# A change to a kernel

A Trainium2 kernel in Tile. Each change is traced through the code before it is run; then its result is given, and at the end why.

## The inputs

From the reference program:

~~~python
D_MODEL = 1024
BATCH = 1
SEQ = 256
DEPTH = 2
GRID_W = 64
CTX_LEN = 256
N_EVEN = (DEPTH + 1) // 2
N_ODD = DEPTH // 2
EPS = 1e-6
ROPE_BASE = 10000.0
CHUNK = 128
Q_BLOCK = 128
RET_HEADS = 8
RET_DK = 64
RET_DV = 64
RET_WIDTH = RET_HEADS * RET_DV
SSD_HEADS = 8
SSD_HEADDIM = 64
SSD_INNER = SSD_HEADS * SSD_HEADDIM
SSD_GROUPS = 2
SSD_STATE = 128
SSD_CONV = 5
CONV_CH = SSD_INNER + 2 * SSD_GROUPS * SSD_STATE
IN0_SPLITS = [RET_WIDTH, 2 * RET_WIDTH, 3 * RET_WIDTH, 4 * RET_WIDTH, 4 * RET_WIDTH + SSD_INNER, 4 * RET_WIDTH + SSD_INNER + CONV_CH]
IN0_WIDTH = 4 * RET_WIDTH + SSD_INNER + CONV_CH + 2 * SSD_HEADS
MIX0_WIDTH = RET_WIDTH + SSD_INNER
MLA_HEADS = 16
QK_NOPE = 64
QK_ROPE = 32
V_HEAD = 64
KV_RANK = 256
Q_RANK = 768
IN1_WIDTH = Q_RANK + KV_RANK + QK_ROPE
MLA_WIDTH = MLA_HEADS * V_HEAD
_FF_CEIL = -(-8 * D_MODEL // 3)
D_FF = -(-_FF_CEIL // 256) * 256
kernel_name = 'hybrid_retention_ssd_mla_prefix_dit'
~~~

The reference program's inputs, by name, type and shape:

~~~text
x: float32 [1, 256, 1024]
c: float32 [1, 1024]
ctx: float32 [1, 256, 1024]
c_ctx: float32 [1024]
w_ada: float32 [2, 1024, 6144]
b_ada: float32 [2, 6144]
w_ffn_gate: float32 [2, 1024, 2816]
w_ffn_up: float32 [2, 1024, 2816]
w_ffn_down: float32 [2, 2816, 1024]
ret_ssd_w_in: float32 [1, 1024, 3600]
ssd_conv_w: float32 [1, 5, 1024]
ssd_conv_b: float32 [1, 1024]
ssd_dt_bias: float32 [1, 2, 8]
ssd_a_log: float32 [1, 2, 8]
ssd_d: float32 [1, 8]
ssd_norm_w: float32 [1, 512]
ret_decay_logit: float32 [1, 2, 8]
ret_gn_w: float32 [1, 512]
ret_ssd_w_out: float32 [1, 1024, 1024]
mla_w_in: float32 [1, 1024, 1056]
mla_q_norm_w: float32 [1, 768]
mla_w_uq: float32 [1, 768, 1536]
mla_kv_norm_w: float32 [1, 256]
mla_w_ukv: float32 [1, 256, 2048]
mla_w_out: float32 [1, 1024, 1024]
final_norm_w: float32 [1024]
~~~

## The kernel

This version passes the check below. Parts that the changes do not touch are left out, as marked.

~~~python
from contextlib import ExitStack
from collections import deque
import numpy as np
import concourse.bass as bass
import concourse.tile as tile
from concourse import mybir
from concourse._compat import with_exitstack
F32 = mybir.dt.float32
F32R = mybir.dt.float32r
I32 = mybir.dt.int32
AF = mybir.ActivationFunctionType
ALU = mybir.AluOpType
AX = mybir.AxisListType
PSUM = bass.MemoryType.PSUM
EPS = 1e-6
NHEAP = 75
LA = 4
LD = 2
PVD = 1
F1 = 3
AS = 1
F2 = 6
MS = {mybir.EngineType.PE}
NRAW = 4
CTX = (0, 256)
LAT = (256, 512)
PC, PBA, PCW, PCB, PGN, PSN, PD, PDT, PAL, PDL, PQN, PKN, PFN = 0, 16, 112, 152, 160, 164, 168, 172, 188, 204, 220, 226, 228
PID, PS2, PS8 = 236, 364, 366
NPRM = 374
CPM, CPR, CEB, CLO = 0, 128, 256, 258
NCST = 386
MAGIC = 0x5F3759DF
class Feed:
    def __init__(self, nc, rawp, tile):
        self.nc, self.rawp, self.tile = nc, rawp, tile
        self.loads, self.units = [], []
        self.raw, self.parts = {}, {}
        self.nl = self.ns = self.nu = 0
        self.last = {}
    def add(self, ap, parts):
        li, c = len(self.loads), 0
        self.loads.append((ap, sum(parts)))
        for n in parts:
            self.last[li] = len(self.units)
            self.units.append((li, c, n))
            c += n
    def load_to(self, li):
        while self.nl <= min(li, len(self.loads) - 1):
            ap, n = self.loads[self.nl]
            t = self.rawp.tile([128, 2112], F32, tag="raw", name="raw")
            self.nc.sync.dma_start(out=t[:, 0:n], in_=ap)
            self.raw[self.nl] = t
            self.nl += 1
    def split_to(self, u, eng=None):
        while self.ns <= min(u, len(self.units) - 1):
# ... lines 56 to 58 left out
            hi, lo = self.tile("wh", F32R), self.tile("wl", F32R)
# ... lines 60 to 66 left out
    def get(self, la):
        u = self.nu
        self.nu += 1
        self.split_to(u + la)
        return self.parts.pop(u)
@with_exitstack
def hybrid_kernel(ctx, tc, xin, prm_in, cst_in, ph_in, wad0, wadr, wad, wv, win0, win, wo0, wgu, wdn, wi1, wukv, wuq, wo1, out, dbg=None):
    nc = tc.nc
    PE, DVE, ACT, POOL = nc.tensor, nc.vector, nc.scalar, nc.gpsimd
    dbg = dbg or {}
    CSE, GSE = DVE, DVE
    cpool = ctx.enter_context(tc.tile_pool(name="cpool", bufs=1))
    small = ctx.enter_context(tc.tile_pool(name="small", bufs=24))
    rawp = ctx.enter_context(tc.tile_pool(name="rawp", bufs=NRAW))
    heap = ctx.enter_context(tc.tile_pool(name="heap", bufs=NHEAP))
    dram = ctx.enter_context(tc.tile_pool(name="dram", bufs=1, space=bass.MemoryType.DRAM))
    psp = ctx.enter_context(tc.tile_pool(name="psp", bufs=8, space=PSUM))
    def T(nm, dt=F32):
        return heap.tile([128, 528], dt, tag="t", name=nm)[:, 0:512]
    def B(nm):
        return psp.tile([128, 512], F32, tag="b", name=nm)
    def S(nm, n=96, dt=F32):
        return small.tile([128, 96], dt, tag="s", name=nm)[:, 0:n]
    def dump(name, src, rows=128):
        if name in dbg:
            nc.sync.dma_start(out=dbg[name], in_=src)
    prm = cpool.tile([128, NPRM], F32, tag="prm", name="prm")
    cst = cpool.tile([128, NCST], F32, tag="cst", name="cst")
    ones = cpool.tile([128, 128], F32, tag="ones", name="ones")
    ident = prm[:, PID:PID + 128]
    feed = Feed(nc, rawp, lambda nm, dt: heap.tile([128, 528], dt, tag="t", name=nm))
# ... lines 98 to 106 left out
    def add_ffn(i):
        for half in range(2):
            for m in range(11):
                feed.add(wgu[i, half * 11 + m], K8 * 2)
            for m in range(8):
                feed.add(wdn[i, half * 8 + m], [512, 512, 384])
# ... lines 113 to 122 left out
    add_ffn(1)
    def split(x, nm, cols=(0, 512)):
        c0, c1 = cols
        hi, lo = T(nm + "h", F32R), T(nm + "l", F32R)
        ACT.copy(hi[:, c0:c1], x[:, c0:c1])
        DVE.tensor_tensor(lo[:, c0:c1], x[:, c0:c1], hi[:, c0:c1].bitcast(F32), op=ALU.subtract)
        return hi, lo
    def mm3(ps, wh, wl, xh, xl, first, last):
        PE.matmul(ps, wh, xh, start=first, stop=False)
        PE.matmul(ps, wh, xl, start=False, stop=False)
        PE.matmul(ps, wl, xh, start=False, stop=last)
    def gemm(x, nk, cols=(0, 512)):
        c0, c1 = cols
        ps = B("g")
        for k in range(nk):
            if k % 4 == 0:
                wh, wl = feed.get(LA)
            xh, xl = x[k]
            w = slice((k % 4) * 128, (k % 4 + 1) * 128)
            mm3(ps[:, c0:c1], wh[:, w], wl[:, w], xh[:, c0:c1], xl[:, c0:c1], k == 0, k == nk - 1)
        return ps
    def gemm_group(x, nk, n_t, cols=(0, 512), on_k=None):
        cols = cols if isinstance(cols, list) else [cols] * n_t
        w = [[feed.get(0) for _ in range((nk + 3) // 4)] for _ in range(n_t)]
        pss = [B("g") for _ in range(n_t)]
        for k in range(nk):
            if on_k:
                on_k(k)
            if k == nk - 1:
                feed.split_to(feed.nu - 1 + LA)
            xh, xl = x[k]
            s = slice((k % 4) * 128, (k % 4 + 1) * 128)
            for n, ps in enumerate(pss):
                c0, c1 = cols[n]
                wh, wl = w[n][k // 4]
                mm3(ps[:, c0:c1], wh[:, s], wl[:, s], xh[:, c0:c1], xl[:, c0:c1], k == 0, k == nk - 1)
        return pss
    def rsqrt(x, n):
        i = S("ri", n, I32)
        DVE.tensor_scalar(out=i, in0=x.bitcast(I32), scalar1=1, scalar2=None, op0=ALU.logical_shift_right)
        r = S("rj", n, I32)
        DVE.tensor_scalar(out=r, in0=i, scalar1=-1, scalar2=MAGIC, op0=ALU.mult, op1=ALU.add)
        r = r.bitcast(F32)
        for a, b, c in ((0.5, None, -1.5), (0.375 ** 0.5, -1.25 / 0.375 ** 0.5, 1.875)):
            t, r2 = S("rt", n), S("rr", n)
            DVE.scalar_tensor_tensor(out=t, in0=r, scalar=a if b else -a, in1=r, op0=ALU.mult, op1=ALU.mult)
            DVE.tensor_tensor(t, t, x, op=ALU.mult)
            if b:
                DVE.scalar_tensor_tensor(out=t, in0=t, scalar=b, in1=t, op0=ALU.add, op1=ALU.mult)
            DVE.scalar_tensor_tensor(out=r2, in0=t, scalar=abs(c), in1=r, op0=ALU.add, op1=ALU.mult)
            r = r2
        return r
    def softplus(x, n):
        na, e, d, s, z, t, m = (S("sp%d" % i, n) for i in range(7))
        DVE.scalar_tensor_tensor(out=na, in0=x, scalar=-1.0, in1=x, op0=ALU.mult, op1=ALU.min)
        ACT.activation(e, na, AF.Exp)
        DVE.tensor_scalar(out=d, in0=e, scalar1=2.0, scalar2=None, op0=ALU.add)
        DVE.reciprocal(d, d)
        DVE.tensor_tensor(s, e, d, op=ALU.mult)
        DVE.tensor_tensor(z, s, s, op=ALU.mult)
        DVE.tensor_scalar(out=t, in0=z, scalar1=1.0 / 15, scalar2=None, op0=ALU.mult)
        for c in (13, 11, 9, 7, 5, 3):
            DVE.scalar_tensor_tensor(out=t, in0=t, scalar=1.0 / c, in1=z, op0=ALU.add, op1=ALU.mult)
        DVE.scalar_tensor_tensor(out=t, in0=t, scalar=1.0, in1=s, op0=ALU.add, op1=ALU.mult)
        DVE.tensor_scalar(out=m, in0=x, scalar1=0.0, scalar2=None, op0=ALU.max)
        r = S("spr", n)
        DVE.scalar_tensor_tensor(out=r, in0=t, scalar=2.0, in1=m, op0=ALU.mult, op1=ALU.add)
        return r
    def bcast_rows(r, nch):
        ps = B("rb")
        for c in range(nch):
            PE.matmul(ps[:, c * 128:(c + 1) * 128], r[:, c:c + 1].to_broadcast([128, 128]), ident, start=True, stop=True)
        return ps
    def rstd(sumsqs, chunks, n):
        ps = B("st")
        nch = len(chunks)
        ms = None
        for i, q in enumerate(sumsqs):
            o = i * nch
            for j, c in enumerate(chunks):
                PE.matmul(ps[:, o + j:o + j + 1], q[:, c * 128:(c + 1) * 128], ones[:, 0:1], start=True, stop=True)
            m = S("ms", nch)
            if ms is None:
                DVE.tensor_scalar(out=m, in0=ps[:, o:o + nch], scalar1=1.0 / n, scalar2=EPS, op0=ALU.mult, op1=ALU.add)
            else:
                DVE.scalar_tensor_tensor(out=m, in0=ps[:, o:o + nch], scalar=1.0 / n, in1=ms, op0=ALU.mult, op1=ALU.add)
            ms = m
        return bcast_rows(rsqrt(ms, nch), nch)
    class SumSq:
        def __init__(self, cols):
            self.cols, self.acc = cols, []
        def add(self, x, last=False):
            c0, c1 = self.cols
            q = T("sq")
            ACT.activation(q[:, c0:c1], x[:, c0:c1], AF.Square)
            if last or not self.acc:
                self.acc.append(q)
            else:
                POOL.tensor_tensor(self.acc[0][:, c0:c1], self.acc[0][:, c0:c1], q[:, c0:c1], op=ALU.add)
    mod = [cpool.tile([128, 48, 2], F32, tag="mod%d" % l, name="mod%d" % l) for l in range(2)]
    badj = cpool.tile([128, 2, 48], F32, tag="badj", name="badj")
    csil = cpool.tile([128, 8, 32], F32, tag="csil", name="csil")
    piece_in, piece_ps = {}, {}
    def piece_load(k):
        piece_in[k] = [T("pc") for _ in range(4)]
        for g in range(4):
            nc.sync.dma_start(out=piece_in[k][g], in_=wad0[k, g])
    def piece_mm(k):
        t = piece_in.pop(k)
        ps = piece_ps[k] = B("ad")
        for i in range(2):
            for g in range(4):
                PE.matmul(ps[32 * g:32 * g + 32, 0:256], csil[:, 2 * g + i, :], t[g][:, i * 256:i * 256 + 256], start=(i == 0), stop=(i == 1), tile_position=(0, 32 * g))
    def piece_sel(k):
        ev = T("adev")
        ACT.copy(ev[:, 0:256], piece_ps.pop(k)[:, 0:256])
        p2 = B("ad2")
        for b in range(2):
            PE.matmul(p2[:, 2 * b:2 * b + 2], ev[:, b * 128:(b + 1) * 128], prm[:, PS2:PS2 + 2], start=True, stop=True)
        m = mod[0][:, 0:16, :].rearrange("p (s k) r -> p s k r", s=2)[:, :, k, :]
        bb = badj[:, 0, 0:16].rearrange("p (s k) -> p s k", s=2)[:, :, k:k + 1]
        DVE.tensor_tensor(m, p2[:, 0:4].rearrange("p (s r) -> p s r", s=2), bb.to_broadcast([128, 2, 2]), op=ALU.add)
# ... lines 245 to 247 left out
    def ada_load(n=1):
        for _ in range(n):
# ... lines 250 to 252 left out
            if i < 16 or i >= 32:
                r = rawp.tile([128, 2112], F32, tag="raw", name="ar")
# ... lines 255 to 264 left out
        ps = B("ad")
# ... lines 266 to 288 left out
    def ada_all():
        for i in range(5):
            yield from ada_gen(i)
            ada_done[0] = i + 1
    ada_it = ada_all()
    def ada_step(n=1):
        for _ in range(n):
            next(ada_it, None)
    def ada_until(i):
        while ada_done[0] < i:
            if next(ada_it, "end") == "end":
                break
    def modulate(h, rb, l, shift, scale, parts, x):
        c0, c1 = parts[0][0], parts[-1][1]
        def on_k(k):
            u, a, hi, lo = T("nu"), T("na"), T("xh", F32R), T("xl", F32R)
            DVE.tensor_tensor(u[:, c0:c1], h[k][:, c0:c1], rb[:, 0:c1 - c0], op=ALU.mult)
            for p, q, r in parts:
                sc, sh = mod[l][:, scale * 8 + k, r:r + 1], mod[l][:, shift * 8 + k, r:r + 1]
                ACT.activation(hi[:, p:q], u[:, p:q], AF.Identity, bias=sh, scale=sc)
                DVE.tensor_scalar(out=a[:, p:q], in0=u[:, p:q], scalar1=sc, scalar2=sh, op0=ALU.mult, op1=ALU.add)
            DVE.tensor_tensor(lo[:, c0:c1], a[:, c0:c1], hi[:, c0:c1].bitcast(F32), op=ALU.subtract)
            x.append((hi, lo))
        return on_k
    BOTH = [(0, 256, 1), (256, 512, 0)]
    LATP = [(256, 512, 0)]
# ... lines 315 to 325 left out
    cc = prm[:, PC:PC + 16]
    th = S("th", 16)
    ACT.activation(th, cc, AF.Tanh, scale=0.5)
    DVE.tensor_scalar(out=th, in0=th, scalar1=0.5, scalar2=0.5, op0=ALU.mult, op1=ALU.add)
# ... lines 330 to 332 left out
        DVE.tensor_scalar(out=badj[:, :, o:o + 8], in0=badj[:, :, o:o + 8], scalar1=1.0, scalar2=None, op0=ALU.add)
    with tc.manual_schedule(engines=MS):
        sps = [B("st") for _ in range(4)]
        acc = [None, None]
        NS = 2
# ... lines 338 to 353 left out
        ms = S("ms", 4)
# ... lines 355 to 360 left out
        rb = bcast_rows(r, 4)
        piece_sel(0)
        rs = T("rs")
        ACT.copy(rs, rb)
        DVE.tensor_tensor(h[0], h[0], rb, op=ALU.mult)
        rb = None
        for k in range(1, 8):
            POOL.tensor_tensor(h[k], h[k], rs, op=ALU.mult)
    x0 = []
    def on_k(k):
        a, hi, lo = T("na"), T("xh", F32R), T("xl", F32R)
        for p, q, r in BOTH:
            sc, sh = mod[0][:, 8 + k, r:r + 1], mod[0][:, k, r:r + 1]
            ACT.activation(hi[:, p:q], h[k][:, p:q], AF.Identity, bias=sh, scale=sc)
            DVE.tensor_scalar(out=a[:, p:q], in0=h[k][:, p:q], scalar1=sc, scalar2=sh, op0=ALU.mult, op1=ALU.add)
        DVE.tensor_tensor(lo, a, hi.bitcast(F32), op=ALU.subtract)
        x0.append((hi, lo))
    gps = [B("g") for _ in range(6)]
    def group_mm(k):
        xh, xl = x0[k]
        w = [feed.get(2) for _ in range(2)]
        for n, ps in enumerate(gps):
            wh, wl = w[n // 3]
            sl = slice((n % 3) * 128, (n % 3 + 1) * 128)
            mm3(ps, wh[:, sl], wl[:, sl], xh, xl, k == 0, k == 7)
# ... lines 386 to 409 left out
    la_r = cpool.tile([128, 16], F32, tag="lar", name="la_r")
    nd = S("nd", 16)
    DVE.tensor_scalar(out=nd, in0=prm[:, PDL:PDL + 16], scalar1=-1.0, scalar2=None, op0=ALU.mult)
    spd = softplus(nd, 16)
    DVE.tensor_scalar(out=la_r, in0=spd, scalar1=-1.0, scalar2=None, op0=ALU.mult)
    na = cpool.tile([128, 16], F32, tag="na", name="na")
    ACT.activation(na, prm[:, PAL:PAL + 16], AF.Exp)
    DVE.tensor_scalar(out=na, in0=na, scalar1=-1.0, scalar2=None, op0=ALU.mult)
    def silu(u, eng):
        t = T("th")
        ACT.activation(t, u, AF.Tanh)
        if eng is DVE:
            DVE.scalar_tensor_tensor(out=u, in0=t, scalar=1.0, in1=u, op0=ALU.add, op1=ALU.mult)
        else:
            ACT.activation(t, t, AF.Copy, bias=1.0)
            eng.tensor_tensor(u, u, t, op=ALU.mult)
    chalf = cpool.tile([128, 48], F32, tag="chalf", name="chalf")
    DVE.tensor_scalar(out=chalf, in0=prm[:, PCW:PCW + 48], scalar1=0.5, scalar2=None, op0=ALU.mult)
    def conv(m, src, eng=None):
        eng = eng or DVE
        acc = T("cv")
        w = lambda d: chalf[:, 5 * m + d:5 * m + d + 1]
        ACT.activation(acc, src, AF.Identity, bias=chalf[:, 40 + m:41 + m], scale=w(2))
        a3 = acc.rearrange("p (s t) -> p s t", s=2)
        p3 = src.rearrange("p (s t) -> p s t", s=2)
        for d in (0, 1, 3, 4):
            o = d - 2
            lo, hi = max(0, -o), 256 - max(0, o)
            eng.scalar_tensor_tensor(out=a3[:, :, lo:hi], in0=p3[:, :, lo + o:hi + o], scalar=w(d), in1=a3[:, :, lo:hi], op0=ALU.mult, op1=ALU.add)
        return acc
    vc = [T("vc") for _ in range(4)]
    dtr = S("dtr", 64).rearrange("p (c n) -> p c n", c=4)
    wvp = [feed.get(0) for _ in range(8)]
    xbc = []
    for c in range(4):
# ... lines 445 to 457 left out
        for hf in range(2):
# ... lines 459 to 463 left out
            DVE.tensor_tensor(vc[c][:, hf * 256:(hf + 1) * 256].rearrange("p (n d) -> p n d", n=4), v3,
                              sm.unsqueeze(2).to_broadcast([128, 4, 64]), op=ALU.add)
            DVE.tensor_tensor(dtr[:, c, hf * 8:hf * 8 + 8], ps[:, 256:264], prm[:, PDT + hf * 8:PDT + hf * 8 + 8], op=ALU.add)
    wvp = vps = ps = None
    for c in range(4):
        dump("vc%d" % c, vc[c])
    dump("x0h", x0[0][0].bitcast(F32))
    tri = T("tri")
    nc.sync.dma_start(out=tri, in_=ph_in[0])
    rop = T("rop")
    nc.sync.dma_start(out=rop, in_=ph_in[1])
    efc, ebc = T("ef"), T("eb")
    nc.sync.dma_start(out=efc, in_=ph_in[2])
    nc.sync.dma_start(out=ebc, in_=ph_in[3])
    spt = softplus(dtr.rearrange("p c n -> p (c n)"), 64)
    dt = cpool.tile([128, 4, 16], F32, tag="dt", name="dt")
    DVE.tensor_copy(dt, spt.rearrange("p (c n) -> p c n", c=4))
    la = cpool.tile([128, 4, 16], F32, tag="la", name="la")
    DVE.tensor_tensor(la, dt, na.unsqueeze(1).to_broadcast([128, 4, 16]), op=ALU.mult)
    ddt = cpool.tile([128, 4, 8], F32, tag="ddt", name="ddt")
    DVE.tensor_tensor(ddt, dt[:, :, 0:8], dt[:, :, 8:16], op=ALU.subtract)
    cum = cpool.tile([128, 4, 16], F32, tag="cum", name="cum")
    tot = cpool.tile([128, 4, 16], F32, tag="tot", name="tot")
    wj = cpool.tile([128, 4, 16], F32, tag="wj", name="wj")
    etot = cpool.tile([128, 4, 16], F32, tag="etot", name="etot")
    cumd = dram.tile([24, 512], F32, tag="cumd", name="cumd")
    wfar = cpool.tile([128, 16], F32, tag="wfar", name="wfar")
# ... lines 491 to 508 left out
        DVE.tensor_scalar(out=cx[0:8, 128:256], in0=cumr[0:8, 384:512], scalar1=cumr[0:8, 383:384], scalar2=None, op0=ALU.add)
        DVE.tensor_scalar(out=cx[32:40, 256:384], in0=cumr[32:40, 256:384], scalar1=cumr[32:40, 384:385], scalar2=None, op0=ALU.add)
# ... lines 511 to 514 left out
        DVE.tensor_tensor(wj, tot, cum, op=ALU.subtract)
        ACT.activation(wj, wj, AF.Exp)
        DVE.tensor_tensor(wj, wj, dt, op=ALU.mult)
# ... lines 518 to 538 left out
    xst = []
    def xs_transpose():
        for c in range(4):
            ps = B("tp")
            for m in range(4):
                PE.transpose(ps[:, m * 128:(m + 1) * 128], xbc[m][:, c * 128:(c + 1) * 128], ident)
            t = T("xst")
            ACT.copy(t, ps)
            xst.append(t)
            yield
    yssd = []
    xm = [None] * 8
    raw = {}
    ysp = [None]
    def ssd_scores(g):
        bm, cm = xbc[4 + g], xbc[6 + g]
        res = []
        for parts in (((0, 0, 512),), ((1, 0, 512),), ((2, 256, 512), (3, 256, 512))):
            ps = B("sc")
            o = 0
            for j, i0, i1 in parts:
                PE.matmul(ps[:, o:o + i1 - i0], bm[:, j * 128:(j + 1) * 128], cm[:, i0:i1], start=True, stop=True)
                o += i1 - i0
            t = T("sc")
            ACT.copy(t, ps)
            res.append(t)
        xbc[4 + g] = xbc[6 + g] = None
        return res
    bcs = {}
    def bc_load(hd):
        for d in range(3):
            bcs[hd, d] = T("bc")
            nc.sync.dma_start(out=bcs[hd, d], in_=cumd[8 * d + hd:8 * d + hd + 1, :].to_broadcast([128, 512]))
    def ssd_mask(hd, sc):
        if hd < 7:
            bc_load(hd + 1)
        u = [bcs.pop((hd, d)) for d in range(3)]
        M, sel = T("M"), T("sel")
        v4 = lambda t: t.rearrange("p (c i) -> p c i", c=4)
        v22 = lambda t: t.rearrange("p (a b i) -> p a b i", a=2, b=2)
        POOL.tensor_tensor(v4(M), v4(u[0]), cum[:, :, hd:hd + 1].to_broadcast([128, 4, 128]), op=ALU.subtract)
        for c in range(4):
            cc = slice(c * 128, (c + 1) * 128)
            DVE.scalar_tensor_tensor(out=M[:, cc], in0=u[1][:, cc], scalar=cum[:, c, 8 + hd:9 + hd], in1=M[:, cc], op0=ALU.subtract, op1=ALU.min)
            POOL.tensor_scalar(out=sel[:, cc], in0=cst[:, CLO:CLO + 128], scalar1=ddt[:, c, hd:hd + 1], scalar2=dt[:, c, 8 + hd:9 + hd], op0=ALU.mult, op1=ALU.add)
        ACT.activation(M, M, AF.Exp)
        DVE.tensor_tensor(M, M, sel, op=ALU.mult)
        two = sel
        ACT.activation(u[2], u[2], AF.Exp)
        ACT.activation(v22(u[0])[:, :, 1, :], v22(u[0])[:, :, 1, :], AF.Exp)
        ACT.activation(v22(u[1])[:, :, 0, :], v22(u[1])[:, :, 0, :], AF.Exp)
        far = ((wfar[:, hd:hd + 1], wj[:, 0, 8 + hd:9 + hd]), (wj[:, 1, hd:hd + 1], wfar[:, 8 + hd:9 + hd]))
        blk = lambda t, c: t[:, c * 128:(c + 1) * 128]
        am = [T("am") for _ in range(3)]
        a = [am[0], am[1], am[2][:, 0:256], am[2][:, 256:512]]
        for j in range(2):
            i = 1 - j
            DVE.tensor_tensor(blk(a[j], j), blk(sc[j], j), blk(M, j), op=ALU.mult)
            DVE.scalar_tensor_tensor(out=blk(a[j], i), in0=blk(sc[j], i), scalar=wj[:, j, 8 * j + hd:8 * j + hd + 1], in1=blk(u[j], i), op0=ALU.mult, op1=ALU.mult)
            tw = two[:, 256 * j:256 * j + 256]
            POOL.tensor_scalar(out=tw, in0=u[2][:, 0:256], scalar1=far[j][0], scalar2=None, op0=ALU.mult)
            DVE.scalar_tensor_tensor(out=tw, in0=u[2][:, 256:512], scalar=far[j][1], in1=tw, op0=ALU.mult, op1=ALU.add)
            DVE.tensor_tensor(a[j][:, 256:512], sc[j][:, 256:512], tw, op=ALU.mult)
        for j in (2, 3):
            i = 5 - j
            o, oi, d = (j - 2) * 128, (i - 2) * 128, j - 2
            s2 = sc[2][:, d * 256:(d + 1) * 256]
            DVE.tensor_tensor(a[j][:, o:o + 128], s2[:, o:o + 128], blk(M, j), op=ALU.mult)
            DVE.scalar_tensor_tensor(out=a[j][:, oi:oi + 128], in0=s2[:, oi:oi + 128], scalar=wj[:, j, 8 * d + hd:8 * d + hd + 1], in1=blk(u[d], i), op0=ALU.mult, op1=ALU.mult)
        return a
    def pv(ps, hds, v, a):
        for j in range(4):
            i0 = 0 if j < 2 else 256
            for n, hd in enumerate(hds):
                PE.matmul(ps[64 * n:64 * n + 64, i0:512], v[j][:, hd * 64:hd * 64 + 64], a[n][j],
                          start=(j == 0), stop=(j == 3), tile_position=(0, 64 * n))
    def ssd_gen():
        bc_load(0)
        sc = ssd_scores(0)
        yield
        yield from xs_transpose()
        a = {}
        def heads(p):
            ps = B("ys")
            pv(ps, (2 * p, 2 * p + 1), xst, (a.pop(2 * p), a.pop(2 * p + 1)))
            y = xbc[p]
            DVE.scalar_tensor_tensor(out=y, in0=xbc[p], scalar=prm[:, PD + p:PD + p + 1], in1=ps, op0=ALU.mult, op1=ALU.add)
            yssd.append(y)
        for hd in range(8):
            if hd == 4:
                sc = ssd_scores(1)
            a[hd] = ssd_mask(hd, sc)
            yield
            if hd % 2 == PVD % 2 and hd >= PVD:
                heads(len(yssd))
                yield
        for p in range(len(yssd), 4):
            heads(p)
            yield
    def rope(ps, scale):
        t = T("qk")
        ACT.activation(t, ps, AF.Copy, scale=scale)
        return t
    def rope2(t):
        tl = t[:, 256:512]
        ps = B("pm")
        PE.matmul(ps[:, 0:256], cst[:, CPR:CPR + 128], tl, start=True, stop=True)
        r = T("rt")
        DVE.tensor_tensor(r[:, 0:256], ps[:, 0:256], rop[:, 256:512], op=ALU.mult)
        POOL.tensor_tensor(tl, tl, rop[:, 0:256], op=ALU.mult)
        DVE.tensor_tensor(tl, tl, r[:, 0:256], op=ALU.add)
    H2 = (slice(0, 64), slice(64, 128))
    def lay(p):
        t = raw.pop(("k", p))
        ks = [T("ks", F32R) for _ in range(2)]
        for n in range(2):
            a, b = H2[n], H2[1 - n]
            ACT.copy(ks[n][a, :], t[a, :])
            DVE.tensor_tensor(ks[n][b, :], t[a, :], ks[n][a, :].bitcast(F32), op=ALU.subtract)
        t = raw.pop(("q", p))
        qd = [T("qd", F32R) for _ in range(2)]
        ql = T("ql", F32R)
        for n in range(2):
            a, b = H2[n], H2[1 - n]
            ACT.copy(qd[n][a, :], t[a, :])
            POOL.tensor_copy(qd[n][b, :], t[a, :])
            DVE.tensor_tensor(ql[a, :], t[a, :], qd[n][a, :].bitcast(F32), op=ALU.subtract)
        return ks, qd, ql
    yret = {}
    def ret_masks(hd):
        f, b = T("mf"), T("mb")
        ACT.activation(f, efc, AF.Exp, scale=la_r[:, hd:hd + 1])
        ACT.activation(b, ebc, AF.Exp, scale=la_r[:, 8 + hd:9 + hd])
        POOL.affine_select(out=f[:, 0:128], in_=f[:, 0:128], compare_op=ALU.is_ge, fill=0.0, base=0, pattern=[[1, 128]], channel_multiplier=-1)
        POOL.affine_select(out=b[:, 128:256], in_=b[:, 128:256], compare_op=ALU.is_gt, fill=0.0, base=0, pattern=[[-1, 128]], channel_multiplier=1)
        f2 = f.rearrange("p (a b i) -> p a b i", a=2, b=2)
        b2 = b.rearrange("p (a b i) -> p a b i", a=2, b=2)
        POOL.tensor_tensor(f2[:, :, 0, :], f2[:, :, 0, :], b2[:, :, 1, :], op=ALU.add)
        POOL.tensor_tensor(f[:, 384:512], f[:, 384:512], b[:, 0:128], op=ALU.add)
        POOL.tensor_tensor(b[:, 256:384], b[:, 256:384], f[:, 128:256], op=ALU.add)
        POOL.tensor_copy(b2[:, :, 1, :], f2[:, :, 0, :])
        return f, b
    def ret_gen():
        for p in range(4):
            mk = [ret_masks(2 * p), ret_masks(2 * p + 1)]
            yield
            while ("k", p) not in raw:
                yield
            ks, qd, ql = lay(p)
            yield
            yps = B("yr")
            def scores(j):
                i0 = 0 if j < 2 else 256
                w = 512 - i0
                am = []
                for n in range(2):
                    ps = B("rs")
                    s = slice(j * 128, (j + 1) * 128)
                    PE.matmul(ps[:, 0:w], ks[n][:, s], qd[n][:, i0:512], start=True, stop=False)
                    PE.matmul(ps[:, 0:w], ks[n][H2[n], s], ql[H2[n], i0:512], start=False, stop=True)
                    f, b = mk[n]
                    a = T("ra")
                    DVE.tensor_tensor(a[:, 0:w], ps[:, 0:w], (f, b, f, b)[j][:, 0:w], op=ALU.mult)
                    am.append(a)
                return am
            am = scores(0)
            for j in range(4):
                i0 = 0 if j < 2 else 256
                w = 512 - i0
                nx = scores(j + 1) if j < 3 else None
                for n in range(2):
                    hd = 2 * p + n
                    PE.matmul(yps[H2[n], i0:512], vc[j][:, hd * 64:hd * 64 + 64], am[n][:, 0:w], start=(j == 0), stop=(j == 3), tile_position=(0, 64 * n))
                am = nx
                yield
            y, q = T("yr"), T("yq")
            ACT.copy(y, yps)
            ACT.activation(q, yps, AF.Square)
            ks = qd = ql = mk = yps = None
            yield
            ps = B("gn")
            for c in range(4):
                PE.matmul(ps[:, 2 * c:2 * c + 2], q[:, c * 128:(c + 1) * 128], cst[:, CEB:CEB + 2], start=True, stop=True)
            ms = S("ms", 8)
            DVE.tensor_scalar(out=ms, in0=ps[:, 0:8], scalar1=1.0 / 64, scalar2=EPS, op0=ALU.mult, op1=ALU.add)
            r = rsqrt(ms, 8)
            re = T("re")
            DVE.tensor_copy(re.rearrange("p (n d) -> p n d", n=8), r.unsqueeze(2).to_broadcast([128, 8, 64]))
            q = ps = None
            yield
            rb = B("rb")
            for c in range(4):
                PE.matmul(rb[:, c * 128:(c + 1) * 128], re[:, c * 128:(c + 1) * 128], ident, start=True, stop=True)
            DVE.scalar_tensor_tensor(out=y, in0=y, scalar=prm[:, PGN + p:PGN + p + 1], in1=rb, op0=ALU.mult, op1=ALU.mult)
            re = rb = None
            yret[p] = y
            yield
    side = deque([ssd_gen(), ret_gen()])
    def fill(n):
        while n > 0 and side:
            try:
                next(side[0])
                n -= 1
            except StopIteration:
                side.popleft()
    def gate():
        ps = gemm(x0, 8)
        t = T("zg")
        ACT.activation(t, ps, AF.Copy, scale=0.5)
        silu(t, GSE)
        return t
    for p in range(4):
        for key, scale in (("q", 1.0), ("k", 0.125)):
            t = rope(gemm(x0, 8), scale)
            fill(F1)
            rope2(t)
            raw[key, p] = t
            ada_step(AS)
    rop = t = None
    sss = SumSq((0, 512))
    zg = {}
    def gated():
        for p in list(zg):
            if p in yret:
                y = yret.pop(p)
                DVE.tensor_tensor(y, y, zg.pop(p), op=ALU.mult)
                xm[4 + p] = split(y, "m")
    for m in range(8):
        t = gate()
        if m < 4:
            while len(yssd) <= m:
                fill(1)
            y = yssd[m]
            DVE.tensor_tensor(y, y, t, op=ALU.mult)
            sss.add(y, last=(m == 3))
        else:
            zg[m - 4] = t
        if m == 3:
            rs = rstd(sss.acc, [0, 1, 2, 3], 512)
            for p in range(4):
                DVE.scalar_tensor_tensor(out=yssd[p], in0=yssd[p], scalar=prm[:, PSN + p:PSN + p + 1], in1=rs, op0=ALU.mult, op1=ALU.mult)
                xm[p] = split(yssd[p], "m")
            rs = yssd = sss = None
        t = None
        fill(F2)
        gated()
        ada_step(2 - AS)
    fill(1000)
    gated()
    x0 = vc = xst = xbc = zg = yret = None
    efc = ebc = None
    ada_until(1)
    h = []
    for k in range(8):
        t = T("h")
        nc.sync.dma_start(out=t, in_=xin[k])
        h.append(t)
    def residual(k, ps, l, gate, parts):
        for a, b, r in parts:
            DVE.scalar_tensor_tensor(out=h[k][:, a:b], in0=ps[:, a:b], scalar=mod[l][:, gate * 8 + k, r:r + 1], in1=h[k][:, a:b], op0=ALU.mult, op1=ALU.add)
    def project(x, l, gate, parts, tick=lambda: None):
        cols = (parts[0][0], parts[-1][1])
        ss = SumSq(cols)
        k = 0
        pss = gemm_group(x, 8, 4, cols)
        for k in range(8):
            ps = pss[k] if k < 4 else gemm(x, 8, cols)
            residual(k, ps, l, gate, parts)
            ss.add(h[k], last=(k == 7))
            tick()
        return ss
    def ffn(l, ss, parts, started=lambda: None, tick=lambda: None):
        cols = (parts[0][0], parts[-1][1])
        c0, c1 = cols
        chunks = list(range(c0 // 128, c1 // 128))
        rb = rstd(ss.acc, chunks, 1024)
        x = []
        on_k = modulate(h, rb, l, 3, 4, parts, x)
        so = SumSq(cols)
        for half in range(2):
            hid = []
            pre = None
            for m in range(11):
                if half == 0 and m < 2:
                    if m == 0:
                        pre = gemm_group(x, 8, 4, cols, on_k=on_k)
                    pg, pu = pre[2 * m], pre[2 * m + 1]
                else:
                    pre = None
                    pg = gemm(x, 8, cols)
                    pu = gemm(x, 8, cols)
                sg = T("sg")
                ACT.activation(sg[:, c0:c1], pg[:, c0:c1], AF.Silu)
                DVE.tensor_tensor(sg[:, c0:c1], sg[:, c0:c1], pu[:, c0:c1], op=ALU.mult)
                hid.append(split(sg, "hd", cols))
                if half == 0 and m == 1:
                    started()
            if half == 1:
                x = None
            for k in range(8):
                ps = gemm(hid, 11, cols)
                residual(k, ps, l, 5, parts)
                if half == 1:
                    so.add(h[k], last=(k == 7))
                if half == 1:
                    tick()
            hid = None
        return so
    ss = project(xm, 0, 2, BOTH, tick=ada_load)
    xm = None
    dump("h1", h[1])
    ada_until(2)
    ss = ffn(0, ss, BOTH, started=lambda: ada_until(3), tick=ada_load)
    dump("h2", h[1])
    rb = rstd(ss.acc, [0, 1, 2, 3], 1024)
    x1 = []
    on_k = modulate(h, rb, 1, 0, 1, BOTH, x1)
# ... lines 856 to 858 left out
    pss = gemm_group(x1, 8, 7, cols=[(0, 512)] * 3 + [LAT] * 4, on_k=on_k)
# ... lines 860 to 869 left out
    def rope_mla(t, o):
        ps = B("pm")
        tl = t[:, o:o + 256]
        PE.matmul(ps[:, 0:256], cst[:, CPM:CPM + 128], tl, start=True, stop=True)
        r = T("rr")
        DVE.tensor_tensor(r[:, 0:256], ps[:, 0:256], mS, op=ALU.mult)
        DVE.tensor_tensor(tl, tl, mC, op=ALU.mult)
        DVE.tensor_tensor(tl, tl, r[:, 0:256], op=ALU.add)
# ... lines 878 to 882 left out
        ps = pss[3 + m] if m < 4 else gemm(x1, 8, LAT)
        t = T("cq")
        ACT.copy(t[:, 256:512], ps[:, 256:512])
        ssq.add(ps, last=(m == 5))
# ... lines 887 to 895 left out
    SC = float(96.0 ** -0.5)
# ... lines 897 to 900 left out
    def dmar(o, i):
        nc.sync.dma_start(out=o.bitcast(F32), in_=i.bitcast(F32))
    def place_k(p, ps):
        for n in range(2):
            kH[2 * p + n], kL[2 * p + n] = T("kH", F32R), T("kL", F32R)
            hi, lo, s = kH[2 * p + n], kL[2 * p + n], ps[H2[n], :]
            ACT.copy(hi[0:64, :], s)
            DVE.tensor_tensor(lo[0:64, :], s, hi[0:64, :].bitcast(F32), op=ALU.subtract)
            dmar(hi[64:96, :], kpeh[0:32, :])
            dmar(lo[64:96, :], kpel[0:32, :])
    def place_v(c, u, ps):
        v = T("va")
        ACT.copy(v, ps)
        va[c, u] = v
    def place_q(p, ps):
        qH[p], qL[p] = T("qH", F32R), T("qL", F32R)
        for n in range(2):
            o = slice(256 * n, 256 * n + 256)
            s = ps[H2[n], 256:512]
            ACT.copy(qH[p][0:64, o], s)
            DVE.tensor_tensor(qL[p][0:64, o], s, qH[p][0:64, o].bitcast(F32), op=ALU.subtract)
            g = (2 * p + n) % 4
            dmar(qH[p][64:96, o], qpe[p // 2][0][32 * g:32 * g + 32, 0:256])
            dmar(qL[p][64:96, o], qpe[p // 2][1][32 * g:32 * g + 32, 0:256])
# ... lines 925 to 961 left out
    def scores(hd):
        p, o = hd // 2, (hd % 2) * 256
        P = []
# ... lines 965 to 977 left out
    def turn(P, pt):
        for qt in range(2):
            ps = B("tp")
            for c in range(4):
                PE.transpose(ps[:, c * 128:(c + 1) * 128], P[qt][:, c * 128:(c + 1) * 128], ident)
            o = pt.rearrange("p (c q) -> p c q", c=4)[:, :, qt * 128:(qt + 1) * 128]
            (ACT.copy if qt == 0 else DVE.tensor_copy)(o, ps.rearrange("p (c q) -> p c q", c=4))
    def attend(p, pt):
        ps = B("ya")
        for c in range(4):
            for n in range(2):
                hd = 2 * p + n
                PE.matmul(ps[H2[n], 0:256], va[c, hd // 8][:, (hd % 8) * 64:(hd % 8) * 64 + 64], pt[:, n * 1024 + c * 256:n * 1024 + c * 256 + 256],
                          start=(c == 0), stop=(c == 3), tile_position=(0, 64 * n))
        hi, lo = T("oh", F32R), T("ol", F32R)
        ACT.copy(hi[:, 256:512], ps[:, 0:256])
        DVE.tensor_tensor(lo[:, 256:512], ps[:, 0:256], hi[:, 256:512].bitcast(F32), op=ALU.subtract)
        xo.append((hi, lo))
    def attention():
        Ps, pts = {}, {}
        for hd in range(18):
# ... lines 999 to 1005 left out
            if hd >= 2:
                p = (hd - 2) // 2
                if hd % 2 == 0:
                    pts[p] = rawp.tile([128, 2112], F32, tag="raw", name="pt")
# ... lines 1010 to 1015 left out
    for _ in half_steps(0):
# ... lines 1017 to 1022 left out
    for _ in half_steps(1):
# ... lines 1024 to 1027 left out
    for _ in att:
# ... lines 1029 to 1031 left out
    ss = project(xo, 1, 2, LATP)
    xo = None
    dump("h3", h[1][:, 256:512])
    ss = ffn(1, ss, LATP)
    dump("h4", h[1][:, 256:512])
    rb = rstd(ss.acc, [2, 3], 1024)
    for k in range(8):
        o = T("o")
        DVE.scalar_tensor_tensor(out=o[:, 0:256], in0=h[k][:, 256:512], scalar=prm[:, PFN + k:PFN + k + 1], in1=rb[:, 0:256], op0=ALU.mult, op1=ALU.mult)
        (nc.sync if k % 2 == 0 else nc.scalar).dma_start(out=out[k], in_=o[:, 0:256])
def _consts():
    f = np.float32
    p = np.arange(128)
    cst = np.zeros((128, NCST), f)
# ... lines 1046 to 1066 left out
    def tables(rot):
        t = np.arange(256)
        row, col = (t // 64).astype(f), (t % 64).astype(f)
        n = rot // 4
        inv = np.power(f(10000.0), -np.arange(n, dtype=f) / f(n)).astype(f)
        ang = np.concatenate([row[:, None] * inv, col[:, None] * inv], -1).astype(f)
        return np.cos(ang).T, np.sin(ang).T
    c, s = tables(64)
    ph[1, :, 0:256] = np.tile(c, (4, 1))
    ph[1, :, 256:512] = np.tile(np.concatenate([-s, s]), (2, 1))
    c, s = tables(32)
    ph[4, :, 0:256] = np.tile(np.concatenate([c, c]), (4, 1))
    ph[4, :, 256:512] = np.tile(np.concatenate([-s, s]), (4, 1))
    return pc, cst, ph
def _layout(inp):
# ... lines 1082 to 1085 left out
    cols = lambda v: v.reshape(-1, 128).T
    rows = lambda v: np.broadcast_to(v.reshape(1, -1), (128, v.size))
    cc = np.stack([cols(g["c"][0]), cols(g["c_ctx"])], -1).reshape(128, 16)
# ... lines 1089 to 1099 left out
    a["wad"] = np.stack([wa[1][:, s * 2048:(s + 1) * 2048].reshape(8, 128, 4, 512).transpose(0, 2, 1, 3) for s in range(2)])
    def tiles(w, nk, n_per):
        m = w.shape[1] // 128
        t = w.reshape(nk, 128, m, 128).transpose(2, 1, 0, 3).reshape(m, 128, nk * 128)
        return t.reshape(m // n_per, n_per, 128, nk * 128).transpose(0, 2, 1, 3).reshape(m // n_per, 128, n_per * nk * 128)
# ... lines 1105 to 1121 left out
    t = tiles(np.concatenate([w[:, 768:1024], np.tile(w[:, 1024:1056], (1, 4)), w[:, 0:768], w[:, 0:128]], 1), 8, 2)
# ... lines 1123 to 1131 left out
_ORDER = ["xin", "prm", "cst", "ph", "wad0", "wadr", "wad", "wv", "win0", "win", "wo0", "wgu", "wdn", "wi1", "wukv", "wuq", "wo1"]
def kernel(**inputs):
# ... lines 1134 to 1138 left out
    for name in _ORDER:
        a = np.ascontiguousarray(laid[name])
        arrays[f"in_{name}_dram"] = a
        args.append(nc.dram_tensor(f"in_{name}_dram", a.shape, mybir.dt.from_np(a.dtype), kind="ExternalInput").ap())
    out = nc.dram_tensor("out_0_dram", (8, 128, 256), F32, kind="ExternalOutput").ap()
# ... lines 1144 to 1149 left out
~~~

## The check

Each version is built for the chip and then run in the instruction-level simulator with its race detector on. The run must end, and the outputs must be finite and agree with the reference within bounds. A version can fail by a data race, a semaphore race, a deadlock, NaN or inf, wrong values, a read of memory that it has not written, or a refusal by the build. The simulator fills memory that was never written with NaN and refuses most reads of bytes that still belong to an earlier tile. Tile gives a tile its slot at its first write; tiles of one tag take their slots in the order in which the code first writes them, while other ready work may be reordered; a deadlock over slots is found when the kernel is built.

## Change 1, to the kernel above

~~~diff
--- before.py
+++ after.py
@@ -16,10 +16,13 @@
 NHEAP = 75
 LA = 4
 LD = 2
-PVD = 1
+PVD = 2
 F1 = 3
-AS = 1
-F2 = 6
+FA, RK = (1, 4, 7), 3
+RS = 2
+ADA, ADB, FB = (2,), (2,), (1, 3, 4, 5, 7)
+NGP = 5
+F2 = 4
 MS = {mybir.EngineType.PE}
 NRAW = 4
 CTX = (0, 256)
@@ -74,7 +77,7 @@
     nc = tc.nc
     PE, DVE, ACT, POOL = nc.tensor, nc.vector, nc.scalar, nc.gpsimd
     dbg = dbg or {}
-    CSE, GSE = DVE, DVE
+    CSE, GSE, MSE, AFE = DVE, DVE, POOL, DVE
     cpool = ctx.enter_context(tc.tile_pool(name="cpool", bufs=1))
     small = ctx.enter_context(tc.tile_pool(name="small", bufs=24))
     rawp = ctx.enter_context(tc.tile_pool(name="rawp", bufs=NRAW))
@@ -131,7 +134,7 @@
         PE.matmul(ps, wh, xh, start=first, stop=False)
         PE.matmul(ps, wh, xl, start=False, stop=False)
         PE.matmul(ps, wl, xh, start=False, stop=last)
-    def gemm(x, nk, cols=(0, 512)):
+    def gemm(x, nk, cols=(0, 512), mid=None):
         c0, c1 = cols
         ps = B("g")
         for k in range(nk):
@@ -140,6 +143,8 @@
             xh, xl = x[k]
             w = slice((k % 4) * 128, (k % 4 + 1) * 128)
             mm3(ps[:, c0:c1], wh[:, w], wl[:, w], xh[:, c0:c1], xl[:, c0:c1], k == 0, k == nk - 1)
+            if mid:
+                mid(k)
         return ps
     def gemm_group(x, nk, n_t, cols=(0, 512), on_k=None):
         cols = cols if isinstance(cols, list) else [cols] * n_t
@@ -193,7 +198,7 @@
         for c in range(nch):
             PE.matmul(ps[:, c * 128:(c + 1) * 128], r[:, c:c + 1].to_broadcast([128, 128]), ident, start=True, stop=True)
         return ps
-    def rstd(sumsqs, chunks, n):
+    def rstd_r(sumsqs, chunks, n):
         ps = B("st")
         nch = len(chunks)
         ms = None
@@ -207,7 +212,9 @@
             else:
                 DVE.scalar_tensor_tensor(out=m, in0=ps[:, o:o + nch], scalar=1.0 / n, in1=ms, op0=ALU.mult, op1=ALU.add)
             ms = m
-        return bcast_rows(rsqrt(ms, nch), nch)
+        return rsqrt(ms, nch)
+    def rstd(sumsqs, chunks, n):
+        return bcast_rows(rstd_r(sumsqs, chunks, n), len(chunks))
     class SumSq:
         def __init__(self, cols):
             self.cols, self.acc = cols, []
@@ -470,11 +477,6 @@
     dump("x0h", x0[0][0].bitcast(F32))
     tri = T("tri")
     nc.sync.dma_start(out=tri, in_=ph_in[0])
-    rop = T("rop")
-    nc.sync.dma_start(out=rop, in_=ph_in[1])
-    efc, ebc = T("ef"), T("eb")
-    nc.sync.dma_start(out=efc, in_=ph_in[2])
-    nc.sync.dma_start(out=ebc, in_=ph_in[3])
     spt = softplus(dtr.rearrange("p c n -> p (c n)"), 64)
     dt = cpool.tile([128, 4, 16], F32, tag="dt", name="dt")
     DVE.tensor_copy(dt, spt.rearrange("p (c n) -> p c n", c=4))
@@ -548,7 +550,7 @@
             yield
     yssd = []
     xm = [None] * 8
-    raw = {}
+    zg, yret = {}, {}
     ysp = [None]
     def ssd_scores(g):
         bm, cm = xbc[4 + g], xbc[6 + g]
@@ -569,7 +571,7 @@
         for d in range(3):
             bcs[hd, d] = T("bc")
             nc.sync.dma_start(out=bcs[hd, d], in_=cumd[8 * d + hd:8 * d + hd + 1, :].to_broadcast([128, 512]))
-    def ssd_mask(hd, sc):
+    def ssd_exps(hd):
         if hd < 7:
             bc_load(hd + 1)
         u = [bcs.pop((hd, d)) for d in range(3)]
@@ -580,38 +582,40 @@
         for c in range(4):
             cc = slice(c * 128, (c + 1) * 128)
             DVE.scalar_tensor_tensor(out=M[:, cc], in0=u[1][:, cc], scalar=cum[:, c, 8 + hd:9 + hd], in1=M[:, cc], op0=ALU.subtract, op1=ALU.min)
-            POOL.tensor_scalar(out=sel[:, cc], in0=cst[:, CLO:CLO + 128], scalar1=ddt[:, c, hd:hd + 1], scalar2=dt[:, c, 8 + hd:9 + hd], op0=ALU.mult, op1=ALU.add)
+            ACT.activation(sel[:, cc], cst[:, CLO:CLO + 128], AF.Identity, bias=dt[:, c, 8 + hd:9 + hd], scale=ddt[:, c, hd:hd + 1])
         ACT.activation(M, M, AF.Exp)
-        DVE.tensor_tensor(M, M, sel, op=ALU.mult)
-        two = sel
         ACT.activation(u[2], u[2], AF.Exp)
         ACT.activation(v22(u[0])[:, :, 1, :], v22(u[0])[:, :, 1, :], AF.Exp)
         ACT.activation(v22(u[1])[:, :, 0, :], v22(u[1])[:, :, 0, :], AF.Exp)
+        return u, M, sel
+    def ssd_mask(hd, sc, u, M, sel):
+        MSE.tensor_tensor(M, M, sel, op=ALU.mult)
+        two = sel
         far = ((wfar[:, hd:hd + 1], wj[:, 0, 8 + hd:9 + hd]), (wj[:, 1, hd:hd + 1], wfar[:, 8 + hd:9 + hd]))
         blk = lambda t, c: t[:, c * 128:(c + 1) * 128]
-        am = [T("am") for _ in range(3)]
-        a = [am[0], am[1], am[2][:, 0:256], am[2][:, 256:512]]
+        a0 = T("a0")
+        w = lambda d, j: wj[:, j, 8 * d + hd:8 * d + hd + 1]
+        DVE.tensor_tensor(blk(a0, 0), blk(sc[0], 0), blk(M, 0), op=ALU.mult)
+        DVE.tensor_tensor(blk(M, 1), blk(sc[1], 1), blk(M, 1), op=ALU.mult)
+        m2 = M.rearrange("p (c i) -> p c i", c=4)[:, 2:4]
+        DVE.tensor_tensor(m2, sc[2].rearrange("p (c i) -> p c i", c=4)[:, 0:4:3], m2, op=ALU.mult)
+        DVE.scalar_tensor_tensor(out=blk(a0, 1), in0=blk(sc[0], 1), scalar=w(0, 0), in1=blk(u[0], 1), op0=ALU.mult, op1=ALU.mult)
+        DVE.scalar_tensor_tensor(out=blk(u[1], 0), in0=blk(sc[1], 0), scalar=w(1, 1), in1=blk(u[1], 0), op0=ALU.mult, op1=ALU.mult)
+        DVE.scalar_tensor_tensor(out=blk(u[0], 3), in0=blk(sc[2], 1), scalar=w(0, 2), in1=blk(u[0], 3), op0=ALU.mult, op1=ALU.mult)
+        DVE.scalar_tensor_tensor(out=blk(u[1], 2), in0=blk(sc[2], 2), scalar=w(1, 3), in1=blk(u[1], 2), op0=ALU.mult, op1=ALU.mult)
         for j in range(2):
-            i = 1 - j
-            DVE.tensor_tensor(blk(a[j], j), blk(sc[j], j), blk(M, j), op=ALU.mult)
-            DVE.scalar_tensor_tensor(out=blk(a[j], i), in0=blk(sc[j], i), scalar=wj[:, j, 8 * j + hd:8 * j + hd + 1], in1=blk(u[j], i), op0=ALU.mult, op1=ALU.mult)
             tw = two[:, 256 * j:256 * j + 256]
-            POOL.tensor_scalar(out=tw, in0=u[2][:, 0:256], scalar1=far[j][0], scalar2=None, op0=ALU.mult)
+            ACT.activation(tw, u[2][:, 0:256], AF.Copy, scale=far[j][0])
             DVE.scalar_tensor_tensor(out=tw, in0=u[2][:, 256:512], scalar=far[j][1], in1=tw, op0=ALU.mult, op1=ALU.add)
-            DVE.tensor_tensor(a[j][:, 256:512], sc[j][:, 256:512], tw, op=ALU.mult)
-        for j in (2, 3):
-            i = 5 - j
-            o, oi, d = (j - 2) * 128, (i - 2) * 128, j - 2
-            s2 = sc[2][:, d * 256:(d + 1) * 256]
-            DVE.tensor_tensor(a[j][:, o:o + 128], s2[:, o:o + 128], blk(M, j), op=ALU.mult)
-            DVE.scalar_tensor_tensor(out=a[j][:, oi:oi + 128], in0=s2[:, oi:oi + 128], scalar=wj[:, j, 8 * d + hd:8 * d + hd + 1], in1=blk(u[d], i), op0=ALU.mult, op1=ALU.mult)
-        return a
+            AFE.tensor_tensor(tw if j else a0[:, 256:512], sc[j][:, 256:512], tw, op=ALU.mult)
+        return ((0, 0, a0), (1, 128, blk(M, 1)), (1, 0, blk(u[1], 0)), (1, 256, two[:, 256:512]),
+                (2, 256, blk(M, 2)), (2, 384, blk(u[0], 3)), (3, 384, blk(M, 3)), (3, 256, blk(u[1], 2)))
     def pv(ps, hds, v, a):
-        for j in range(4):
-            i0 = 0 if j < 2 else 256
+        for q in range(8):
             for n, hd in enumerate(hds):
-                PE.matmul(ps[64 * n:64 * n + 64, i0:512], v[j][:, hd * 64:hd * 64 + 64], a[n][j],
-                          start=(j == 0), stop=(j == 3), tile_position=(0, 64 * n))
+                j, i0, m = a[n][q]
+                PE.matmul(ps[64 * n:64 * n + 64, i0:i0 + m.shape[1]], v[j][:, hd * 64:hd * 64 + 64], m,
+                          start=(q == 0), stop=(q == 7), tile_position=(0, 64 * n))
     def ssd_gen():
         bc_load(0)
         sc = ssd_scores(0)
@@ -624,10 +628,19 @@
             y = xbc[p]
             DVE.scalar_tensor_tensor(out=y, in0=xbc[p], scalar=prm[:, PD + p:PD + p + 1], in1=ps, op0=ALU.mult, op1=ALU.add)
             yssd.append(y)
+        nx = ssd_exps(0)
+        yield
         for hd in range(8):
             if hd == 4:
                 sc = ssd_scores(1)
-            a[hd] = ssd_mask(hd, sc)
+            ex = nx
+            if hd < 7:
+                nx = ssd_exps(hd + 1)
+                yield
+            if hd == 5:
+                nc.sync.dma_start(out=efc, in_=ph_in[2])
+                nc.sync.dma_start(out=ebc, in_=ph_in[3])
+            a[hd] = ssd_mask(hd, sc, *ex)
             yield
             if hd % 2 == PVD % 2 and hd >= PVD:
                 heads(len(yssd))
@@ -635,6 +648,8 @@
         for p in range(len(yssd), 4):
             heads(p)
             yield
+        xst.clear()
+    raw = {}
     def rope(ps, scale):
         t = T("qk")
         ACT.activation(t, ps, AF.Copy, scale=scale)
@@ -661,10 +676,9 @@
         for n in range(2):
             a, b = H2[n], H2[1 - n]
             ACT.copy(qd[n][a, :], t[a, :])
-            POOL.tensor_copy(qd[n][b, :], t[a, :])
+            ACT.copy(qd[n][b, :], t[a, :])
             DVE.tensor_tensor(ql[a, :], t[a, :], qd[n][a, :].bitcast(F32), op=ALU.subtract)
         return ks, qd, ql
-    yret = {}
     def ret_masks(hd):
         f, b = T("mf"), T("mb")
         ACT.activation(f, efc, AF.Exp, scale=la_r[:, hd:hd + 1])
@@ -678,8 +692,8 @@
         POOL.tensor_tensor(b[:, 256:384], b[:, 256:384], f[:, 128:256], op=ALU.add)
         POOL.tensor_copy(b2[:, :, 1, :], f2[:, :, 0, :])
         return f, b
-    def ret_gen():
-        for p in range(4):
+    def ret_gen(p0, p1):
+        for p in range(p0, p1):
             mk = [ret_masks(2 * p), ret_masks(2 * p + 1)]
             yield
             while ("k", p) not in raw:
@@ -714,7 +728,7 @@
             y, q = T("yr"), T("yq")
             ACT.copy(y, yps)
             ACT.activation(q, yps, AF.Square)
-            ks = qd = ql = mk = yps = None
+            ks = qd = ql = mk = yps = am = nx = f = b = None
             yield
             ps = B("gn")
             for c in range(4):
@@ -730,10 +744,9 @@
             for c in range(4):
                 PE.matmul(rb[:, c * 128:(c + 1) * 128], re[:, c * 128:(c + 1) * 128], ident, start=True, stop=True)
             DVE.scalar_tensor_tensor(out=y, in0=y, scalar=prm[:, PGN + p:PGN + p + 1], in1=rb, op0=ALU.mult, op1=ALU.mult)
-            re = rb = None
             yret[p] = y
+            y = re = rb = None
             yield
-    side = deque([ssd_gen(), ret_gen()])
     def fill(n):
         while n > 0 and side:
             try:
@@ -741,22 +754,54 @@
                 n -= 1
             except StopIteration:
                 side.popleft()
+    todo, zs = [], []
+    def roped():
+        key, p, t = todo.pop()
+        rope2(t)
+        raw[key, p] = t
+    def midA(k):
+        if k in FA:
+            fill(1)
+        if k == RK and todo:
+            roped()
+        if k in ADA:
+            ada_step()
+    def midB(k):
+        if k in FB:
+            fill(1)
+        if k == RK and todo:
+            roped()
+        if k in ADB:
+            ada_step()
+    sss = SumSq((0, 512))
+    def ssd_fin():
+        while len(zs) < 4:
+            yield
+        for m in range(4):
+            DVE.tensor_tensor(yssd[m], yssd[m], zs[m], op=ALU.mult)
+            sss.add(yssd[m], last=(m == 3))
+            if m % 2:
+                yield
+        r = rstd_r(sss.acc, [0, 1, 2, 3], 512)
+        yield
+        rs = bcast_rows(r, 4)
+        for p in range(4):
+            DVE.scalar_tensor_tensor(out=yssd[p], in0=yssd[p], scalar=prm[:, PSN + p:PSN + p + 1], in1=rs, op0=ALU.mult, op1=ALU.mult)
+            xm[p] = split(yssd[p], "m")
+        yield
     def gate():
-        ps = gemm(x0, 8)
+        ps = gemm(x0, 8, mid=midB)
         t = T("zg")
         ACT.activation(t, ps, AF.Copy, scale=0.5)
         silu(t, GSE)
         return t
+    side = deque([ssd_gen(), ret_gen(0, RS), ssd_fin(), ret_gen(RS, 4)])
+    rop, efc, ebc = T("rop"), T("ef"), T("eb")
+    nc.sync.dma_start(out=rop, in_=ph_in[1])
     for p in range(4):
         for key, scale in (("q", 1.0), ("k", 0.125)):
-            t = rope(gemm(x0, 8), scale)
-            fill(F1)
-            rope2(t)
-            raw[key, p] = t
-            ada_step(AS)
-    rop = t = None
-    sss = SumSq((0, 512))
-    zg = {}
+            t = rope(gemm(x0, 8, mid=midA), scale)
+            todo.append((key, p, t))
     def gated():
         for p in list(zg):
             if p in yret:
@@ -766,43 +811,27 @@
     for m in range(8):
         t = gate()
         if m < 4:
-            while len(yssd) <= m:
-                fill(1)
-            y = yssd[m]
-            DVE.tensor_tensor(y, y, t, op=ALU.mult)
-            sss.add(y, last=(m == 3))
+            zs.append(t)
         else:
             zg[m - 4] = t
-        if m == 3:
-            rs = rstd(sss.acc, [0, 1, 2, 3], 512)
-            for p in range(4):
-                DVE.scalar_tensor_tensor(out=yssd[p], in0=yssd[p], scalar=prm[:, PSN + p:PSN + p + 1], in1=rs, op0=ALU.mult, op1=ALU.mult)
-                xm[p] = split(yssd[p], "m")
-            rs = yssd = sss = None
-        t = None
-        fill(F2)
         gated()
-        ada_step(2 - AS)
-    fill(1000)
-    gated()
-    x0 = vc = xst = xbc = zg = yret = None
-    efc = ebc = None
-    ada_until(1)
+    x0 = t = None
     h = []
     for k in range(8):
         t = T("h")
         nc.sync.dma_start(out=t, in_=xin[k])
         h.append(t)
+    t = None
     def residual(k, ps, l, gate, parts):
         for a, b, r in parts:
             DVE.scalar_tensor_tensor(out=h[k][:, a:b], in0=ps[:, a:b], scalar=mod[l][:, gate * 8 + k, r:r + 1], in1=h[k][:, a:b], op0=ALU.mult, op1=ALU.add)
-    def project(x, l, gate, parts, tick=lambda: None):
+    def project(x, l, gate, parts, tick=lambda: None, NG=4, on_k=None):
         cols = (parts[0][0], parts[-1][1])
         ss = SumSq(cols)
         k = 0
-        pss = gemm_group(x, 8, 4, cols)
+        pss = gemm_group(x, 8, NG, cols, on_k=on_k)
         for k in range(8):
-            ps = pss[k] if k < 4 else gemm(x, 8, cols)
+            ps = pss[k] if k < NG else gemm(x, 8, cols)
             residual(k, ps, l, gate, parts)
             ss.add(h[k], last=(k == 7))
             tick()
@@ -844,8 +873,14 @@
                     tick()
             hid = None
         return so
-    ss = project(xm, 0, 2, BOTH, tick=ada_load)
-    xm = None
+    def tail(k):
+        if k == 3:
+            fill(1000)
+            gated()
+            ada_until(1)
+    ss = project(xm, 0, 2, BOTH, tick=ada_load, NG=NGP, on_k=tail)
+    xm = vc = xst = xbc = zg = yssd = None
+    efc = ebc = rop = None
     dump("h1", h[1])
     ada_until(2)
     ss = ffn(0, ss, BOTH, started=lambda: ada_until(3), tick=ada_load)
~~~

### Trace

1. The hunks, in order.
- Constants: `PVD` 2, `F2` 4, new `FA`, `RK`, `RS`, `ADA`, `ADB`, `FB`, `NGP`; `NHEAP` stays 75.
- `gemm` gains `mid`; `rstd` is split into `rstd_r` plus broadcast.
- `rop`, `efc`, `ebc` are created later; the two `ef`/`eb` DMAs move into `ssd_gen` at `hd == 5`.
- `ssd_mask` splits into `ssd_exps` and `ssd_mask`; results reuse M, sel and u instead of three `am` tiles; `pv` runs eight pieces.
- Some Pool work moves to ACT; `ret_gen` takes a range; more names are dropped.
- `midA`, `midB`, `ssd_fin`, `todo`, `zs` replace the loops; `project` gets `NG` and `on_k`; `tail` finishes the side work.

2. Does the new mask algebra equal the old one? Old j=0 holds block 0 = sc0·M0, block 1 = sc0·wj·u0, 256:512 = sc0·two. New `a0` receives the same three writes, so all 512 columns are written. Old j=1 becomes M block 1, u[1] block 0 and `two[:, 256:512]`. For j=2 and 3, `[:, 0:4:3]` picks sc[2] blocks 0 and 3 against M blocks 2 and 3; u[0] block 3 takes sc[2] block 1 with `w(0, 2)`, and u[1] block 2 takes sc[2] block 2 with `w(1, 3)`. Each matches the old formula. Exp covers u[0] blocks 1, 3 and u[1] blocks 0, 2, exactly the ones read. M's subtractions read u[0] and u[1] before those Exps in code order, which Tile orders as hazards.

3. Is the `pv` accumulation sound? Piece q=0 is `(0, 0, a0)`, 512 columns with `start`, so the bits of the whole bank on the written quadrants are cleared and set. The Trainium skill's PSUM page says later matmuls without the flag then add where the bit is set. Pieces land at 128, 0, 256 (256 wide), 256, 384, 384, 256, inside 512. The two heads write partitions 0–63 and 64–127, different quadrants, so neither `start` clears the other. `stop` on a sub-range has no hardware effect.

4. Are the new operands legal? Pool multiplies M by sel, both SBUF. ACT `Identity` with pointer scale and bias is a form used already in `modulate`. ACT `Copy` with pointer scale `far[j][0]` is new; the ScalarE page allows scale as an immediate or a per-partition pointer. `ACT.copy(qd[n][b, :], t[a, :])` moves between partition halves as `ACT.copy` does not elsewhere, but the DVE line for ks crosses the same halves and the operand starts are 0 and 64. The skill states no bar to that for ACT.

5. Are `efc` and `ebc` written before a read? `side` runs `ssd_gen` first; at hd=5 the DMAs are emitted. `ret_masks` is reached only after `ssd_gen` ends. `rop` is loaded before the first q/k gemm. Closed.

6. Does the fill count deliver things in time? `ssd_gen` yields: 1 for scores, 2–5 transposes, 6 exps(0), hd0 7–8, hd1 9–10, hd2 11–13, hd3 14–15, hd4 16–18, hd5 19–20, hd6 21–23, hd7 24, heads(3) 25. Eight q/k gemms with three fills give 24. Eight gates with five give 40: fill 1 ends the SSD, 2–19 are `ret_gen(0, 2)` (nine per pair), 20 finds three `zs` and yields, 21–24 do the rest of `ssd_fin`, 25–40 cover 16 of 18 steps of `ret_gen(2, 4)`.
So xm[0..3] exist after gate 4, and xm[4..6] through `gated()` by gate 6. xm[7] is made in `tail(3)`, before `x[7]` is read at k=7. No `None` is unpacked. The last `todo` entry, ("k", 3), is roped at gate 0, k=3.

7. Does PSUM hold? In `tail`, five group banks are live; `ret_gen` has the `gn` and `rb` steps left, about two more. That is 8 or fewer on the printed lines. During gates: one "g", yr, rs, pm. Closed as far as printed.

8. Do 75 heap slots suffice? A tile keeps its slot until its last use; the counts below go by the names that still refer to tiles, so they may run high. Worst q/k point: gemm 7, k=4, after fill 22. x0 16, vc 4, xbc 4, xst 4, sc 3, rop 1, ef/eb 2, raw 7, a for heads 4, 5, 6 at five tiles each 15, u[2] of ex 1, nx 5, feed 12 (old pair, four pending, new pair). Sum 74. That is one below 75. Whether `tri`, the early `rs` or the ada tiles are still held is in left-out lines. At fill 23 heads(2) frees ten.
At gemm 5, k=4: raw 5, a 10, ex 5, nx 5, bcs 3, xbc 4, others 16+4+4+3+1, feed 12: 72.

9. Gates: gate 7 with x0 16, vc 4, yssd 4, zs 4, sss.acc 2, xm 14, rop/ef/eb 3, feed 10, mk 4, ks/qd/ql 5, ra 4, t 1 gives 71. Fits. In `project`, x0's 16 are gone and the group's weights take 20, with h 8; lower than 75.

10. Is anything held longer? `zs` (4) and `sss.acc` (2) are never dropped in printed lines, where the old code had `sss = None`. Counted by name, that is six more for the rest. FFN: h 8, x 16, hid 22, feed 12, sg 1, ss 2, plus six gives 67: fits. In attention the peak lies in `half_steps`, `attention` and `scores`, which are left out, so it cannot be formed; a slot deadlock there stays possible, unproven.

11. Reordering and races: every new access is on Tile tiles, so reads and overwrites of sel, u and M are ordered. `two` is overwritten by ACT after Pool's read of sel, a tracked hazard. Semaphores are all Tile's.

12. Weighing: the algebra, the accumulation flags, the fill schedule and first writes close. The riskiest item is heap occupancy: 74 of 75 at gemm 7, for which the failure would be a slot deadlock at build. No printed line takes it past 75. The riskiest new access is the `x[k]` read in `project`, closed by `tail(3)` with `fill(1000)` and `gated()`. The forecast is a pass, with deadlock as the main alternative.

Verdict before the run: it passes the check (chance of passing: 63 in 100).

### Result

The version passed the check.

## Why change 1 passed

A near version read memory that it had not written, or went out of bounds:

~~~text
RuntimeError: Attempt to read data for sbuf tensor ef_1232 (id: 246) accessed memory that's potentially conflicting with
  - xst_1299 (line 88, id: 260)
~~~

From that version to this one:

~~~diff
--- before.py
+++ after.py
@@ -19,6 +19,6 @@
 PVD = 2
 F1 = 3
-FA, RK = (1, 3, 5, 7), 3
-RS = 3
+FA, RK = (1, 4, 7), 3
+RS = 2
 ADA, ADB, FB = (2,), (2,), (1, 3, 4, 5, 7)
 NGP = 5
@@ -638,4 +638,7 @@
                 nx = ssd_exps(hd + 1)
                 yield
+            if hd == 5:
+                nc.sync.dma_start(out=efc, in_=ph_in[2])
+                nc.sync.dma_start(out=ebc, in_=ph_in[3])
             a[hd] = ssd_mask(hd, sc, *ex)
             yield
@@ -800,6 +803,4 @@
             t = rope(gemm(x0, 8, mid=midA), scale)
             todo.append((key, p, t))
-    nc.sync.dma_start(out=efc, in_=ph_in[2])
-    nc.sync.dma_start(out=ebc, in_=ph_in[3])
     def gated():
         for p in list(zg):
~~~

The easiest place to break was the first write of `efc` and `ebc`. `T("ef")` only names a tile; Tile gives it a slot at its first write, here a DMA. Code order must therefore put that DMA before `ret_masks` reads `efc`.

In this version `if hd == 5:` issues both DMAs inside `ssd_gen`. `side` lists `ssd_gen()` ahead of `ret_gen(0, RS)`, and `fill` moves on only at `StopIteration`, so the write comes first whatever the fill counts.

The near version issued them after the q/k loop. Its `FA = (1, 3, 5, 7)` gives 8 × 4 = 32 fills there. `ssd_gen` has 25 yields, so fill 26, inside that loop, already ran `ret_masks(0)` and read `ef` before any write of it. The message shows that read of `ef_1232` hitting bytes that conflict with `xst_1299`; likely `xst` tiles still held, or had last held, those bytes.

With `FA = (1, 4, 7)` the loop makes 24 fills, so `ret_gen` starts only in the gates. By count the old DMA place would then also have been in time (not run); the move removes the dependence on the count.

The rule is from the code and the stated slot behaviour, with the message confirming it.

On a chip. No chip run of this version is shown, and a pass in the simulator leaves that open.

The trace in hindsight. The forecast was right. Step 5 decided it, and step 6's counts (25 yields, 24 fills, 40 gate fills) recount correctly.

Step 4 is false in "as `ACT.copy` does not elsewhere": `place_k` and `place_q` copy `ps[H2[n], ...]` into rows 0:64, which for n = 1 crosses from rows 64:128. Step 9's 71 adds up too: inside a fill `ra` is 4 and the feed 10, while at the `get` of k = 4 the feed is 12 but `am = nx` has left `ra` at 2. Step 7's list of banks for the gates is short: fill 1 also takes "ys", `ssd_fin` "st" and "rb", `ret_gen` "gn" and "rb", and `ada_step` "ad" and "ad2".

Step 8's 74, and the 72 and 67, add up. The build result settles the slot-deadlock doubt of steps 8 to 10. Steps 7, 8 and 10 rested partly on left-out lines. Step 12 named the `x[k]` read as the riskiest new access; the near version broke at `ef` instead.

To carry over. When interleaved generators share a tile whose first write moves, count the `next` calls before that write and before the first read. A write issued inside the generator that must finish before the reader starts holds for any fill count.
